# A change to a kernel

A Trainium2 kernel in raw Bass. Each change is traced through the code before it is run; then its result is given, and at the end why.

## The inputs

From the reference program:

~~~python
D_MODEL = 1024
BATCH = 1
SEQ = 1024
DEPTH = 1
GRID_W = 64
D_MIX = D_MODEL
GDN_WIDTH = D_MIX // 2
NA_WIDTH = D_MIX - GDN_WIDTH
GDN_HEAD_DIM = 128
GDN_HEADS = GDN_WIDTH // GDN_HEAD_DIM
NA_HEAD_DIM = 64
NA_HEADS = NA_WIDTH // NA_HEAD_DIM
CONV_WIDTH = 5
GDN_CHUNK = 64
GDN_CONV_CH = 3 * GDN_WIDTH
NA_WIN_R = 8
NA_WIN_C = 16
NA_QBLK_C = 16
NA_KSPAN_C = NA_QBLK_C + NA_WIN_C
D_FF = 4 * D_MODEL
DEEPNORM_ALPHA = (2 * DEPTH) ** 0.25
DEEPNORM_BETA = (8 * DEPTH) ** -0.25
LN_EPS = 1e-5
RMS_EPS = 1e-6
SPLIT_POINTS = (3 * GDN_WIDTH, 4 * GDN_WIDTH, 4 * GDN_WIDTH + 2 * GDN_HEADS, 4 * GDN_WIDTH + 4 * GDN_HEADS)
D_IN = 4 * GDN_WIDTH + 4 * GDN_HEADS + 3 * NA_WIDTH
_first_inputs = first_inputs
_narrow_inputs = first_inputs
HEAD_DIM = 64
N_HEADS = 8
N_KV_HEADS = 2
GQA_GROUP = N_HEADS // N_KV_HEADS
ATTN_WIDTH = N_HEADS * HEAD_DIM
KV_WIDTH = N_KV_HEADS * HEAD_DIM
CONV_WIDTH_2 = D_MODEL - ATTN_WIDTH
MIX_WIDTH = ATTN_WIDTH + CONV_WIDTH_2
WINDOW = 128
def setup_inputs(seed=0):
    out = dict(first_inputs(seed))
    for name, value in second_inputs(seed + 1).items():
        if name != "x":
            out[name + "_2"] = value
    for name, value in third_inputs(seed + 2).items():
        if name != "x":
            out[name + "_3"] = value
    return out
def setup_inputs(seed=0):
    import zlib
    import numpy as np
    out = dict(_drawn_inputs(seed))
    spreads = {}
    factors = {'meta_tokens_3': 5.038,
     'norm_mix_w_3': 3.19,
     'b_gate_3': 5.749,
     'gla_norm_w_3': 17.429,
     'norm_mlp_w_3': 8.0}
    for name, (base, spread) in spreads.items():
        noise = np.random.default_rng([zlib.crc32(name.encode()), seed]).standard_normal(out[name].shape)
        drawn = base * np.exp(spread * noise) if base else spread * noise
        out[name] = jnp.asarray(drawn.astype(out[name].dtype))
    for name, factor in factors.items():
        out[name] = (out[name] * factor).astype(out[name].dtype)
    return out
~~~

## The kernel

This version passes the check below. Parts that the changes do not touch are left out, as marked.

~~~python
from contextlib import ExitStack
import numpy as np
import concourse.bass as bass
from concourse import mybir
F32 = mybir.dt.float32
F32R = mybir.dt.float32r
I32 = mybir.dt.int32
ALU = mybir.AluOpType
ACT = mybir.ActivationFunctionType
AX = mybir.AxisListType
P = 128
D = 1024
DC = D // P
T = 1024
HALF = 512
# ... lines 16 to 29 left out
GRID = 64
# ... lines 31 to 39 left out
for _name, _w in [
# ... lines 41 to 44 left out
    ("mix_g_3", 8), ("b_gate", 2), ("gla_g", 1), ("conv_w_3", 12), ("mlp_g_3", 8), ("final_g", 8),
    ("eps5", 1), ("eps6", 1), ("zero", 1), ("one", 1),
]:
    PARAMS[_name] = (_n, _w)
    _n += _w
NPARAM = _n
CONSTS = {}
_n = 0
for _name, _w in [("ident", 128), ("ones", 128), ("ones_half", 128), ("fold", 64)]:
    CONSTS[_name] = (_n, _w)
    _n += _w
NCONST = _n
GDN_LEVELS = 7
def lay_consts():
    i = np.arange(P)
    c = np.zeros((P, NCONST), np.float32)
    by_name = {
        "ident": np.eye(P), "ones": np.ones((P, P)),
        "ones_half": (i[:, None] // 64) == (i[None, :] // 64),
        "fold": (i[:, None] % 64) == np.arange(64)[None, :],
    }
    for name, (first, width) in CONSTS.items():
        c[:, first:first + width] = by_name[name]
# ... lines 68 to 78 left out
def lay_gdn_levels():
    s = np.arange(P)
    out = np.zeros((P, 2, P), np.float32)
    for d in range(2):
        for l in range(GDN_LEVELS):
            b, n = 1 << l, GRID >> l
            first = P - (P >> l)
            out[:, d, first:first + n] = (s[:, None] // (2 * b) == np.arange(n)[None, :]) & (s[:, None] // b % 2 == d)
# ... lines 87 to 92 left out
def build_program(nc, g):
    ctx = ExitStack()
    with ctx:
        base = -(-nc.sbuf_base // 64) * 64
        end = nc.sbuf_usable_end // 64 * 64
        class Region:
            def __init__(self, start, stop):
                self.at, self.stop = start, stop
            def take(self, name, shape, dt=F32):
                size = -(-4 * int(np.prod(shape[1:])) // 32) * 32
                assert self.at + size <= self.stop, (name, self.at + size - self.stop)
                t = nc.alloc_sbuf_tensor_at(name, shape, dt, offset=self.at)
                self.at += size
                return t
        def sem(name):
            return ctx.enter_context(nc.semaphore(name))
        def param(name, j=0, n=1):
            return params[:, bass.ds(j + PARAMS[name][0], n)]
        def const(name):
            return consts[:, CONSTS[name][0]:CONSTS[name][0] + CONSTS[name][1]]
        keep = Region(base, end)
        x_at = keep.at
        xT = keep.take("xT", [P, DC, T])
        w_raw, w_lo, w_hi = [], [], []
        for z in range(SLOTS):
            w_lo.append(Region(keep.at, end).take(f"w_lo{z}", [P, UNIT], F32R))
# ... lines 119 to 124 stand in the diff
        a = keep.take("a", [P, 2, 2, DC, W], F32R)
        ops_end = keep.at
        a_half = (ops_end - arena) // 2
# ... lines 128 to 133 stand in the diff
        h_lo = mlp.take("h_lo", [P, RING, HALF], F32R)
        u_act = mlp.take("u_act", [P, 2, HALF])
        u_sq = mlp.take("u_sq", [P, 2, HALF])
        out_at = mlp.at
        ps = ctx.enter_context(nc.psum_tensor("ps", [P, 8, HALF], F32))
# ... lines 139 to 149 left out
        loaded = sem("loaded")
# ... lines 151 to 157 left out
        class Unit:
            def __init__(self, kind, src=None, half=0, j=0, gr=0, pool="bg", meta=False, gate=None):
                self.kind, self.src, self.half, self.j, self.gr, self.pool = kind, src, half, j, gr, pool
# ... lines 161 to 164 left out
        NV = 4
# ... lines 166 to 201 left out
        def split_dve(dve, u):
            dve.wait_ge(w_hi_done[u.z], u.turn + 1)
            nc.vector.tensor_tensor(w_lo[u.z][:, :], w_raw[u.z][:, :], w_hi[u.z][:, :].bitcast(F32),
                                    ALU.subtract).then_inc(w_split[u.z], 1)
        def passes(z):
            return (w_hi[z], 0), (w_hi[z], 1), (w_lo[z], 0)
        def unit_pe(pe, u):
# ... lines 209 to 231 left out
            if u.kind == "down":
                for k in range(FG // P):
                    if u.j == 0:
                        pe.wait_ge(hid_ready, u.first + k + 1)
# ... lines 236 to 268 left out
        def unit_act(act, u):
# ... lines 270 to 279 left out
            if u.kind == "up":
                s = u.chunk % 2
                unit_done(act, u)
                bias = param("b1", 4 * u.gr + u.j) if u.bias else 0.0
                nc.scalar.activation(u_act[:, s, :], ps[:, u.bank, :], ACT.Relu, bias=bias).then_inc(bank_free(u), 1)
# ... lines 285 to 289 left out
        def unit_dve(dve, u):
# ... lines 291 to 299 left out
            if u in last_down:
                for c in range(2):
# ... lines 302 to 305 left out
                    one = tokens(u.half)[:, 2 * u.j + c, :]
                    nc.vector.tensor_tensor(one, one, ps[:, u.bank + c, :], ALU.add).then_inc(bank_free(u) if c else tail_added, 1)
# ... lines 308 to 310 left out
            if u.kind == "down":
                unit_done(dve, u)
                two = tokens(u.half)[:, 2 * u.j:2 * u.j + 2, :]
                nc.vector.tensor_tensor(two, two, ps[:, u.bank:u.bank + 2, :], ALU.add).then_inc(bank_free(u), 1)
            if u.kind == "out":
# ... lines 316 to 318 left out
                one = xT[:, u.j, u.half * HALF:(u.half + 1) * HALF]
                nc.vector.tensor_tensor(one, one, ps[:, u.bank, :], ALU.add).then_inc(bank_free(u), 1)
# ... lines 321 to 330 left out
        def mix_split_dve(dve, h, src, turn, chunks):
            for c in chunks:
                dve.wait_ge(mix_hi[h], DC * turn + c + 1)
                nc.vector.tensor_tensor(a[:, h, 1, c, META:W], src[:, c, :], a[:, h, 0, c, META:W].bitcast(F32),
                                        ALU.subtract).then_inc(mix_ready[h], 1)
        def mix_gate(turn):
            return lambda pe, h, k: pe.wait_ge(mix_ready[h], DC * turn + k + 1)
        n_names = ["pre", "sum", "cen", "sq", "rs", "scaled", "hi", "split"]
        n_sem = [{name: sem(f"n_{name}{h}") for name in n_names} for h in range(2)]
        n_count = [{name: 0 for name in n_names} for h in range(2)]
        class Norm:
            def __init__(self, half, gamma, beta=None, eps="eps6", split=True, res=None, after=None, chained=False, scratch=None, first=False):
                self.half, self.gamma, self.beta, self.eps, self.split, self.res = half, gamma, beta, eps, split, res
                self.after, self.chained, self.x = after, chained, tokens(half)
                self.q = mixh if scratch is None else scratch
                self.rs = self.q[:, DC - 1, :]
# ... lines 347 to 353 stand in the diff
            def wait(self, eng, name, n):
                eng.wait_ge(self.s[name], self.at[name] + n)
# ... lines 356 to 362 stand in the diff
            m.wait(act, "rs", 1)
            nc.scalar.activation(m.rs, m.rs, ACT.Exp, scale=-0.5).then_inc(m.s["rs"], 1)
        def square_act(m, i):
            nc.scalar.activation(m.q[:, 4 * i:4 * i + 4, :], m.x[:, 4 * i:4 * i + 4, :], ACT.Square).then_inc(m.s["sq"], 1)
        def hi_act(act, m, c, src, bias):
            m.wait(act, "scaled", c + 1)
            if bias is None:
                nc.scalar.activation(a[:, m.half, 0, c, META:W], src, ACT.Copy).then_inc(m.s["hi"], 1)
            else:
                nc.scalar.activation(a[:, m.half, 0, c, META:W], src, ACT.Identity, bias=bias).then_inc(m.s["hi"], 1)
        def fold_dve(m):
            nc.vector.tensor_tensor(m.q[:, 0:4, :], m.q[:, 0:4, :], m.q[:, 4:8, :], ALU.add).then_inc(m.s["pre"], 1)
        def fold_on_dve(dve, m, n):
# ... lines 376 to 393 stand in the diff
        def ln_act(act, m):
            yield
            yield
            m.wait(act, "cen", 1)
# ... lines 398 to 404 left out
            for part in range(2):
                for c in range(4 * part, 4 * part + 4):
                    if m.split:
                        hi_act(act, m, c, m.x[:, c, :], param(m.beta, c))
                    else:
                        m.wait(act, "scaled", c + 1)
                        nc.scalar.activation(m.x[:, c, :], m.x[:, c, :], ACT.Identity, bias=param(m.beta, c)).then_inc(m.s["hi"], 1)
                yield
            yield
        def ln_dve(dve, m):
            m.start(dve)
            nc.vector.tensor_tensor(m.q[:, 0:4, :], m.x[:, 0:4, :], m.x[:, 4:8, :], ALU.add).then_inc(m.s["pre"], 1)
            fold_on_dve(dve, m, 1)
            yield
            m.wait(dve, "sum", 1)
            for i in range(2):
                part = m.x[:, 4 * i:4 * i + 4, :]
                nc.vector.scalar_tensor_tensor(part, ps[:, m.bank, :].unsqueeze(1).to_broadcast([P, 4, HALF]), -1.0 / D, part,
                                               op0=ALU.mult, op1=ALU.add).then_inc(m.s["cen"], 1)
            yield
# ... lines 425 to 431 stand in the diff
                x = m.x[:, c, :]
                m.wait(dve, "hi", c + 1)
                nc.vector.scalar_tensor_tensor(a[:, m.half, 1, c, META:W], x, param(m.beta, c), a[:, m.half, 0, c, META:W].bitcast(F32),
                                               op0=ALU.add, op1=ALU.subtract).then_inc(m.s["split"], 1)
# ... lines 436 to 449 left out
                    low(c)
            yield
        RMS_PARTS = [(0, 3), (3, 6), (6, 8)]
        def rms_pe(pe, m):
# ... lines 454 to 460 stand in the diff
        def rms_act(act, m):
            m.start(act)
            square_act(m, 0)
            yield
# ... lines 465 to 473 left out
        def rms_dve(dve, m):
# ... lines 475 to 478 left out
            fold_on_dve(dve, m, 1)
            yield
            yield
            def low(c):
                m.wait(dve, "hi", c + 1)
                nc.vector.tensor_tensor(a[:, m.half, 1, c, META:W], m.q[:, c % 6, :], a[:, m.half, 0, c, META:W].bitcast(F32),
                                        ALU.subtract).then_inc(m.s["split"], 1)
# ... lines 486 to 503 left out
        def last_pe(pe, m):
            for _ in range(3):
                yield
            m.wait(pe, "pre", 3)
# ... lines 508 to 510 left out
                last = nc.tensor.matmul(ps[:, m.bank, :], const("ones"), m.q[:, c, :], start=(i == 0), stop=(i == 2))
            last.then_inc(m.s["sum"], 1)
            yield
        def last_act(act, m):
            for j in range(3):
# ... lines 516 to 519 left out
                for c in range(2 * j, min(2 * j + 2, POOL_TILES)):
                    nc.scalar.activation(m.x[:, c, :], m.x[:, c, :], ACT.Copy, scale=param(m.gamma, c)).then_inc(tail_gamma[0], 1)
# ... lines 522 to 528 left out
            m.wait(act, "sum", 1)
            nc.scalar.activation(u_act[:, 0, :], ps[:, m.bank, :], ACT.Ln, bias=param(m.eps), scale=1.0 / D).then_inc(m.s["rs"], 1)
            m.wait(act, "rs", 1)
            nc.scalar.activation(u_act[:, 1, :], u_act[:, 0, :], ACT.Exp, scale=-0.5).then_inc(m.s["rs"], 1)
            nc.scalar.activation(ps[:, m.bank + 1, :], u_act[:, 0, :], ACT.Exp, scale=-0.5).then_inc(m.s["rs"], 1)
            yield
        def last_fold_dve(dve, m):
            m.wait(dve, "pre", 2)
            nc.vector.tensor_tensor(m.q[:, 0, :], m.q[:, 0, :], m.q[:, 1, :], ALU.add).then_inc(m.s["pre"], 1)
        def last_dve(dve, m):
            yield
            for j in (1, 2):
                m.wait(dve, "sq", j + 1)
                if j == 2:
                    m.wait(dve, "pre", 1)
                nc.vector.tensor_tensor(m.q[:, 0:2, :], m.q[:, 0:2, :], m.q[:, 2 * j:2 * j + 2, :], ALU.add).then_inc(m.s["pre"], 1)
# ... lines 545 to 571 left out
        main = Region(mix_end, end)
# ... lines 573 to 579 left out
        staged_at = main.at
        staged = main.take("staged", [P, T])
        n_zq = [Region(staged_at + 2048 * i, end).take(f"n_zq{i}", [P, NP, P]) for i in range(2)]
        main_tail = Region(staged_at + 4096, end)
        o_part = Region(ops_end, mix_end)
# ... lines 585 to 587 left out
        g_sqh = Region(ops_end, mix_end).take("g_sqh", [P, T], F32R)
        g_sql = Region(ops_end + 4 * T, mix_end).take("g_sql", [P, T], F32R)
        first_rows = Region(ops_end + 8 * T, mix_end)
        g_row0 = [first_rows.take(f"g_row0{d}", [P, GH, P]) for d in range(2)]
        g_dec0 = [Region(ops_end + (4 + 2 * d) * T, mix_end).take(f"g_dec0{d}", [P, GH, P]) for d in range(2)]
        g_qk0 = [Region(ops_end + (12 + 2 * d) * T, mix_end).take(f"g_qk0{d}", [P, GH, P]) for d in range(2)]
        xs = Region(x_at, x_at + 4 * DC * T)
# ... lines 595 to 601 stand in the diff
        n_mask = xs2.take("n_mask", [P, GRID])
        G_LOG, G_CUM, G_TOT, G_BETA, G_NEGDEC, G_KDEC, G_LAST, G_TMP = range(8)
        G_CUMB, G_NCUM = G_TOT, G_TMP
        def gate(i):
            return g_gates[:, i].rearrange("p d c h -> p (d c h)")
        x_res = [sem(f"x_res{h}") for h in range(2)]
        g_names = ["tap", "silu", "sq", "sum", "ln", "rs", "norm", "tr", "vt"]
        g_split = sem("g_split")
        gp = {name: sem(f"gp_{name}") for name in g_names}
        g_pads, gg_in, gg_tr, gg, gg_act, gg_sum = (sem(name) for name in ["g_pads", "gg_in", "gg_tr", "gg", "gg_act", "gg_sum"])
        tail_gamma = (gg_tr, 2)
        stored, nb_in, nb_rows, nb_done = sem("stored"), sem("nb_in"), sem("nb_rows"), sem("nb_done")
        nv_pe, nv_act = sem("nv_pe"), sem("nv_act")
        def ab1_act(act, u):
            nc.scalar.activation(g_ab[:, :], ps[0:16, u.bank:u.bank + 2, :].rearrange("p b n -> p (b n)"), ACT.Copy)\
# ... lines 617 to 623 stand in the diff
                act.wait_ge(gp["tap"], NT * u.j)
            nc.scalar.activation(g_raw[:, 2:T + 2], banks(u.bank), ACT.Copy).then_inc(bank_free(u), 1)
        def store1_act(act, u):
            if u.nth:
                act.wait_ge(stored, 16 * u.nth)
# ... lines 629 to 638 left out
        def nv1_pe(pe, u):
# ... lines 640 to 645 left out
            end = u.j == NV - 1
            for at, b in enumerate(NV_LAST if end else range(TC)):
                t0 = META + P * (b % HB)
                for k in range(2):
                    for i, (w, low) in enumerate(passes(u.z)):
                        last = nc.tensor.matmul(ps[:, b, :], a[:, b // HB, low, 2 * u.j + k, t0:t0 + P], w[:, k * HALF:(k + 1) * HALF],
                                                start=(u.j == 0 and k == 0 and i == 0), stop=(end and k == 1 and i == 2))
                if end and at < TC - 1:
                    last.then_inc(nv_pe, 1)
                if end and at == 3:
                    pe.wait_ge(nv_act, NV_LAST.index(gbank(0, 2)) + 1)
                    keys_keys(pe, 0, 0)
                if end and at == 5:
# ... lines 659 to 661 left out
        def nv1_act(act):
            for at, b in enumerate(NV_LAST):
                if at < TC - 1:
                    act.wait_ge(nv_pe, at + 1)
# ... lines 666 to 677 left out
        def conv1_dve(dve, i):
# ... lines 679 to 684 left out
            for tap in range(NT):
# ... lines 686 to 688 left out
                else:
                    dve.wait_ge(gp["tap"], NT * i + tap)
                    ins = nc.vector.scalar_tensor_tensor(out[:, :], g_raw[:, tap:tap + T], w, out[:, :], op0=ALU.mult, op1=ALU.add)
                ins.then_inc(gp["tap"], 1)
        def heads_dve(dve):
            for step in range(3 * GH + 3):
                if step < 3 * GH:
                    conv1_dve(dve, step)
                h, t = (step - 3) // 3, (step - 3) % 3
                if step >= 3 and t < 2:
                    dve.wait_ge(gp["sq"], 2 * h + t + 1)
                    nc.vector.tensor_tensor(g_sql[:, :], g_sq[:, :], g_sqh[:, :].bitcast(F32), ALU.subtract).then_inc(g_split, 1)
                h, t = (step - 4) // 3, (step - 4) % 3
                if step >= 4 and t < 2:
# ... lines 703 to 707 left out
        def square1_act(act, h, j):
            n = 2 * h + j
            if n:
                act.wait_ge(gp["sum"], n)
# ... lines 712 to 714 left out
        def rstd1_act(act, h, j):
            n = 2 * h + j
            act.wait_ge(gp["sum"], n + 1)
            if h:
                act.wait_ge(gp["norm"], n - 1)
            nc.scalar.activation(g_rs[j][:, :], banks(4), ACT.Ln, bias=param("eps6")).then_inc(gp["ln"], 1)
            act.wait_ge(gp["ln"], n + 1)
            nc.scalar.activation(g_rs[j][:, :], g_rs[j][:, :], ACT.Exp, scale=-0.5).then_inc(gp["rs"], 1)
        def heads_act(act):
            for step in range(3 * GH + 3):
                h, t = (step - 3) // 3, (step - 3) % 3
# ... lines 726 to 733 stand in the diff
                        nc.scalar.activation(g_act[h % 2][j][:, :], g_act[h % 2][j][:, :], ACT.Silu).then_inc(gp["silu"], 1)
                    act.preload_act_table_set(LOG_EXP)
                    square1_act(act, h, 0)
                if t == 1:
# ... lines 738 to 744 left out
        def heads_pe(pe):
            for step in range(3 * GH + 3):
                h, t = (step - 3) // 3, (step - 3) % 3
                if step >= 3 and t:
# ... lines 749 to 752 left out
                    for b in range(2):
                        for i, part in enumerate((g_sqh, g_sql)):
                            last = nc.tensor.matmul(ps[:, 4 + b, :], ones_r[:, :], part[:, b * HALF:(b + 1) * HALF], start=(i == 0), stop=(i == 1))
                    last.then_inc(gp["sum"], 1)
                if step >= 3 and t == 1:
# ... lines 758 to 763 left out
                    for c in range(TC):
                        last = nc.tensor.transpose(banks(6)[:, c * P:(c + 1) * P], g_act[h % 2][2][:, c * P:(c + 1) * P], const("ident"))
# ... lines 766 to 770 left out
        def gates_pe(pe):
# ... lines 772 to 774 left out
                last = nc.tensor.transpose(ps[:, 6, c * 16:(c + 1) * 16], g_ab[:, c * P:(c + 1) * P], const("ident")[0:16, 0:16])
# ... lines 776 to 780 left out
            nc.tensor.matmul(ps[:, 6, 0:64], const("ones"), gate(G_LOG), start=True, stop=True).then_inc(gg_sum, 1)
            yield
            pe.wait_ge(gg, 11)
            nc.tensor.transpose(ps[0:2 * TC * GH, 7, P:2 * P], gate(G_CUM), const("ident")).then_inc(gg_tr, 1)
            yield
        def gates_dve(dve):
            steps = [0]
            def step(ins):
# ... lines 789 to 794 left out
            bias = param("dt_bias", 0, 8).rearrange("p (d h) -> p d h", d=2)
# ... lines 796 to 817 left out
            step(nc.vector.tensor_tensor(gate(G_CUMB), gate(G_CUM), gate(G_TMP), ALU.subtract))
            step(nc.vector.tensor_scalar(gate(G_NCUM), gate(G_CUM), -1.0, None, ALU.mult))
            step(nc.vector.scalar_tensor_tensor(gate(G_NEGDEC), gate(G_NEGDEC), -1.0, gate(G_BETA), op0=ALU.mult, op1=ALU.mult))
# ... lines 821 to 823 left out
            nc.vector.memset(g_raw[:, T + 2:T + 4], 0.0).then_inc(g_pads, 1)
            yield
        def gates_act(act):
# ... lines 827 to 831 left out
            nc.scalar.activation(gate(G_TMP), gate(G_TMP), ACT.Ln, bias=param("one")).then_inc(gg_act, 1)
# ... lines 833 to 844 left out
        def front_pe(pe):
            a_half, b_half = ln_in
            def add(bank, tile, start, stop):
                return nc.tensor.matmul(ps[:, bank, :], const("ones"), tile, start=start, stop=stop)
            def squares(m, bank):
                for i in range(DC // 2):
                    m.wait(pe, "sq", i + 1)
                    for c in (2 * i, 2 * i + 1):
# ... lines 853 to 858 stand in the diff
                last = add(4, a_half.x[:, c, :], c == 0, c == DC - 1)
            last.then_inc(a_half.s["sum"], 1)
            pe.wait_ge(x_in[1][0], 16)
            for c in range(2):
                add(6, b_half.x[:, c, :], c == 0, False)
            squares(a_half, 5)
            for i in range(3):
                b_half.wait(pe, "pre", i + 1)
                last = add(6, b_half.q[:, i, :], False, i == 2)
            last.then_inc(b_half.s["sum"], 1)
# ... lines 869 to 881 left out
                        if h and k == DC - 1:
                            last.then_inc(mm_done[u.z], 1)
        def residual_act(act, m, c):
            m.wait(act, "split", c + 1)
            nc.scalar.activation(m.x[:, c, :], m.x[:, c, :], ACT.Identity, bias=resb[:, 0, c:c + 1], scale=ALPHA).then_inc(x_res[m.half], 1)
        def front_act(act):
            a_half, b_half = ln_in
            def squares(m):
                for i in range(DC // 2):
                    m.wait(act, "cen", i + 1)
                    two = slice(2 * i, 2 * i + 2)
# ... lines 893 to 898 stand in the diff
            rstd_act(act, a_half, 5, 2)
            squares(b_half)
            for c in range(2):
                high(a_half, c)
# ... lines 903 to 913 left out
        def front_dve(dve):
            a_half, b_half = ln_in
            def centre(m, bank):
                m.wait(dve, "sum", 1)
# ... lines 918 to 921 left out
            def low(m, c):
                m.wait(dve, "hi", c + 1)
                nc.vector.scalar_tensor_tensor(a[:, m.half, 1, c, META:W], m.x[:, c, :], param(m.beta, c), a[:, m.half, 0, c, META:W].bitcast(F32),
                                               op0=ALU.add, op1=ALU.subtract).then_inc(m.s["split"], 1)
            centre(a_half, 4)
            for i in range(3):
                dve.wait_ge(x_in[1][i + 1], 16)
                nc.vector.tensor_tensor(b_half.q[:, i, :], b_half.x[:, 2 * i + 2, :], b_half.x[:, 2 * i + 3, :], ALU.add).then_inc(b_half.s["pre"], 1)
# ... lines 930 to 974 left out
        go = {name: sem(f"go_{name}") for name in ["sq", "sum", "ln", "rs", "norm", "end"]}
# ... lines 976 to 1009 left out
        def quads(d):
            first = GRID * d + 32 * d
# ... lines 1012 to 1015 left out
        def lev_mask(l, d):
            n = GRID >> l
            first = P - (P >> l)
# ... lines 1019 to 1033 left out
        def identity_act(act, d):
            nc.scalar.activation(g_Dt[d][:, :, :], const("ident").unsqueeze(1).to_broadcast([P, GH, P]), ACT.Copy).then_inc(gs["ident"], 1)
        def first_level(dve, n, d):
# ... lines 1037 to 1043 left out
            dve.wait_ge(gs["ident"], once(n, d))
            dve.wait_ge(gs["lev"], level(n, d, 0))
            part = halves(g_Dt[d][:, :, :], 0, 1 - d)
            nc.vector.tensor_tensor(part, part, halves(g_gu[d][:, :, :], 0, 1 - d), ALU.subtract).then_inc(gs["Dt"], 1)
# ... lines 1048 to 1089 left out
                    last = nc.tensor.transpose(pbank(b)[:, h, :], src[:, h, :], const("ident"))
# ... lines 1091 to 1198 left out
        def gdn_dve(dve):
# ... lines 1200 to 1202 left out
            for n, s in gdn_slots():
# ... lines 1204 to 1229 left out
                if 1 <= s <= 12 and s % 2 == 0 and n >= 0:
                    if l == NL - 1:
                        dve.wait_ge(gs["X"], upper(n, 1, l))
                    for d in range(2):
                        dve.wait_ge(gs["X"], upper(n, d, l))
                        for part, pairs in quarters(l) if l < NL - 1 else [(side(d), slice(0, 1))]:
                            block = halves(g_Dt[d][:, :, :], l, 1 - d)[part, :, pairs]
                            ins = nc.vector.tensor_tensor(block, block, halves(pbank(gbank(d, 2)), l, 1 - d)[part, :, pairs], ALU.subtract)
                        ins.then_inc(gs["Dt"], 1)
                if s in (2, 4) and 0 < n < TC:
# ... lines 1240 to 1242 left out
                    for h in range(GH):
                        ins = nc.vector.scalar_tensor_tensor(g_S[d][:, h, :], g_S[d][:, h, :], gcol(G_LAST, m, d, h),
                                                             pbank(gbank(d, 0))[:, h, :], op0=ALU.mult, op1=ALU.add)
                    ins.then_inc(gs["S"], 1)
                if s in (7, 9) and n > 0:
# ... lines 1248 to 1250 left out
                    for h in range(GH):
                        ins = nc.vector.scalar_tensor_tensor(g_R[d][:, h, :], pbank(gbank(d, 0))[:, h, :], gcol(G_NEGDEC, n, d, h),
# ... lines 1253 to 1263 left out
        def gdn_pool(pool):
            pool.wait_ge(gg_in, 32)
            pool.wait_ge(gp["norm"], 2 * GH)
            for d in range(2):
                pool.wait_ge(row_in[d], 16)
                nc.gpsimd.tensor_tensor(g_dec0[d][:, :, :], gmask(d, 2), rows_of(0, d), ALU.subtract).then_inc(gs["t1"], 1)
            for d in range(2):
                nc.gpsimd.tensor_tensor(g_qk0[d][:, :, :], rows_of(0, d), gmask(d, 1), ALU.add).then_inc(gs["t0"], 1)
            for n in range(TC):
# ... lines 1273 to 1279 left out
                if n + 1 < TC:
                    for d in range(2):
                        pool.wait_ge(row_in[d], 16 * (n + 2))
                        pool.wait_ge(gs["A"], once(n, d))
                        nc.gpsimd.tensor_tensor(g_dec[d][:, :, :], gmask(d, 2), rows_of(n + 1, d), ALU.subtract).then_inc(gs["t1"], 1)
# ... lines 1285 to 1328 left out
                    last = nc.tensor.transpose(ps[:, 6 + c % 2, t * P:(t + 1) * P], n_s[:, c, t * P:(t + 1) * P], const("ident"))
# ... lines 1330 to 1371 left out
                                last = nc.tensor.matmul(ps[part, 7, c * GRID:(c + 1) * GRID], n_z[part, c, :], const("fold")[part, :],
                                                        start=True, stop=True)
                        last.then_inc(na["f"], 1)
                yield
        def na_act(act):
# ... lines 1377 to 1386 left out
            for i in range(GDN_STEPS):
                for k, p in na_rows(i):
# ... lines 1389 to 1405 left out
                    if p == 10:
# ... lines 1407 to 1410 left out
                        nc.scalar.activation(n_small[:, N_R, :], n_small[:, N_R, :], ACT.Exp, scale=-0.5).then_inc(na["r"], 1)
# ... lines 1412 to 1424 left out
        def na_dve(dve):
            def biased(k, c):
# ... lines 1427 to 1429 left out
                for j, (t0, t1, _, dr) in enumerate(spans(k)):
                    bias = n_bias[:, c, dr:dr + (t1 - t0) // GRID, :].rearrange("p r x -> p (r x)")
# ... lines 1432 to 1466 left out
        OUT_FIRST = 14 * (TC // 2 + 1)
        def out_at_slot(n, s):
            pieces = []
            for i in range(IN_LOOP):
                at = 14 * n + s - OUT_FIRST - 7 * i
# ... lines 1472 to 1483 left out
        def out_sum(pe, i, bank):
            pe.wait_ge(go["sq"], i + 1)
            nc.tensor.matmul(ps[:, bank, :], const("ones"), four(squares(i)), start=True, stop=True).then_inc(go["sum"], 1)
        def out_rs(act, i, bank):
            act.wait_ge(go["sum"], i + 1)
            nc.scalar.activation(four(squares(i)), ps[:, bank, :], ACT.Ln, bias=param("eps6"), scale=1.0 / P).then_inc(go["ln"], 1)
            act.wait_ge(go["ln"], i + 1)
            nc.scalar.activation(squares(i), squares(i), ACT.Exp, scale=-0.5).then_inc(go["rs"], 1)
        def out_norm(dve, i):
# ... lines 1493 to 1497 left out
            nc.vector.tensor_tensor(part, part, g_qT[:, :, toks(OUT_CHUNKS[i])], ALU.mult).then_inc(go["end"], 1)
# ... lines 1499 to 1532 left out
        def mix1_lo(dve, h, places):
            for i in places:
                c = MIX_ORDER[i]
                dve.wait_ge(mix_hi[h], i + 1)
                nc.vector.tensor_tensor(a[:, h, 1, c, META:W], mixT[:, c, h * HALF:(h + 1) * HALF], a[:, h, 0, c, META:W].bitcast(F32),
                                        ALU.subtract).then_inc(mix_ready[h], 1)
# ... lines 1539 to 1546 left out
        def end1_act(act):
# ... lines 1548 to 1553 left out
            act.wait_ge(go["end"], 6)
# ... lines 1555 to 1561 left out
        def late1_act(act):
# ... lines 1563 to 1569 left out
            act.wait_ge(go["end"], 8)
# ... lines 1571 to 1684 left out
        (sq_sq, sq_raw, sq_sum, sq_ln, sq_rs, sq_done) = (sem(f"sq_{name}") for name in ["sq", "raw", "sum", "ln", "rs", "done"])
# ... lines 1686 to 1693 left out
        def t5_pool(pool):
            pool.wait_ge(go["end"], TC)
# ... lines 1696 to 1725 left out
        def hist2_act(act, h):
            if h:
                act.wait_ge(sa["end"], sa0["end"] + HB)
# ... lines 1729 to 1766 left out
        def v2_act(act, u):
            nc.scalar.activation(s_vT[u.half][:, :], ps[:, u.bank, :], ACT.Copy).then_inc(bank_free(u), 1)
# ... lines 1769 to 1771 left out
                last = nc.tensor.transpose(ps[:, u.bank, c * P:(c + 1) * P], s_vT[u.half][:, c * P:(c + 1) * P], const("ident"))
# ... lines 1773 to 1783 left out
                nc.tensor.matmul(ps[:, qks2[h][i].bank + 1, :], const("ones_half"), mixh[:, i % 2, :], start=True, stop=True)\
                    .then_inc(sq_sum, 1)
                yield
        def norm2_act(act, h):
            for i in range(NQK):
# ... lines 1789 to 1793 left out
                nc.scalar.activation(rs, ps[:, qks2[h][i].bank + 1, :], ACT.Ln, bias=param("eps6"), scale=1.0 / HD).then_inc(sq_ln, 1)
                act.wait_ge(sq_ln, n + 1)
                nc.scalar.activation(rs, rs, ACT.Exp, scale=-0.5).then_inc(sq_rs, 1)
# ... lines 1797 to 1820 left out
        def swa_pe(pe, h):
            w = s_w[h]
            def turn(b, c):
                pe.wait_ge(sa["p"], sa0["p"] + HQ * b + 2 * c + 2)
                first = 1 if b == 0 else 0
# ... lines 1826 to 1830 left out
            def weigh(b, n, c):
                pe.wait_ge(sa["ptc"], sa0["ptc"] + 4 * b + c + 1)
                first = 1 if b == 0 else 0
# ... lines 1834 to 1846 left out
            for n in range(HB):
# ... lines 1848 to 1873 left out
                if n:
                    pe.wait_ge(sa["end"], sa0["end"] + b)
# ... lines 1876 to 1885 left out
        def swa_act(act, h):
# ... lines 1887 to 1899 left out
            for n in range(HB):
# ... lines 1901 to 1916 left out
                nc.scalar.activation(s_small[:, S_R, 0:1], s_small[:, S_LN, 0:1], ACT.Exp, scale=-0.5).then_inc(sa["r"], 1)
# ... lines 1918 to 1920 left out
        def swa_dve(dve, h):
            w = s_w[h]
            sinks = param("sinks", 0, HQ)
            def outputs(b, n):
                dve.wait_ge(sa["o"], sa0["o"] + b + 1)
                nc.vector.tensor_tensor(mixh[:, 0:4, n * P:(n + 1) * P], ps[:, 7, :].rearrange("p (c x) -> p c x", c=4),
                                        param("attn_g", 0, 4).unsqueeze(2).to_broadcast([P, 4, P]), ALU.mult).then_inc(sa["end"], 1)
            for n in range(HB):
                b = HB * h + n
                ks = keys_of(b)
                for c in range(4):
                    dve.wait_ge(sa["s"], sa0["s"] + 4 * b + c + 1)
                    out, bias = (t[:, 4 * (c // 2):4 * (c // 2) + 4, ks].rearrange("p (j v) x -> p j v x", v=2)[:, :, c % 2, :]
                                 for t in (w["s"], s_bias))
                    scores = ps[:, 4 + c // 2 + 2 * (c % 2), :].rearrange("p (j x) -> p j x", j=2)[:, :, ks]
                    nc.vector.scalar_tensor_tensor(out, scores, float(HD) ** -0.5, bias, op0=ALU.mult, op1=ALU.add).then_inc(sa["sc"], 1)
# ... lines 1937 to 1941 left out
                nc.vector.tensor_tensor(s_small[:, S_SINK, :], sinks, s_small[:, S_MAX, :], ALU.subtract).then_inc(sa["neg"], 1)
# ... lines 1943 to 1969 left out
        def cnorm_pe(pe, h):
            def add(bank):
                nc.tensor.matmul(ps[:, bank, :], const("ones"), c_w[h][:, 0, :], start=True, stop=True).then_inc(cn["sum"], 1)
            yield
            pe.wait_ge(sa["sc"], sa0["sc"] + 4 * HB * (h + 1))
            pe.wait_ge(cn["pre"], cn0["pre"] + 6 * h + 2)
# ... lines 1976 to 1978 left out
            pe.wait_ge(cn["pre"], cn0["pre"] + 6 * h + 4)
# ... lines 1980 to 1983 left out
            pe.wait_ge(cn["pre"], cn0["pre"] + 6 * h + 6)
# ... lines 1985 to 1987 left out
        def cnorm_act(act, h):
            y = mixh[:, CC:, :]
            def rstd(i):
                act.wait_ge(cn["sum"], cn0["sum"] + 3 * h + 2 + i)
                nc.scalar.activation(c_rs[h][:, :], ps[:, 6 - i, :], ACT.Ln, bias=param("eps6"), scale=1.0 / CW).then_inc(cn["ln"], 1)
                act.wait_ge(cn["ln"], cn0["ln"] + 2 * h + i + 1)
                nc.scalar.activation(c_rs[h][:, :], c_rs[h][:, :], ACT.Exp, scale=-0.5).then_inc(cn["rstd"], 1)
# ... lines 1995 to 2001 left out
            for j in range(CC):
                act.wait_ge(cn["norm"], cn0["norm"] + CC * h + j + 1)
                nc.scalar.activation(y[:, j, :], y[:, j, :], ACT.Silu, bias=param("cln_b", j)).then_inc(cn["silu"], 1)
# ... lines 2005 to 2010 left out
            act.wait_ge(sa["end"], sa0["end"] + HB * (h + 1))
# ... lines 2012 to 2015 left out
            for j in range(CC):
                act.wait_ge(cn["end"], cn0["end"] + CC * h + j + 1)
                mix_split_act(act, h, mixh, [CC + j])
            yield
        def cnorm_dve(dve, h):
            y = mixh[:, CC:, :]
            def fold(n):
                nc.vector.tensor_tensor(c_w[h][:, 0:2, :], c_w[h][:, 0:2, :], c_w[h][:, 2:4, :], ALU.add).then_inc(cn["pre"], 1)
                fold_two(n)
            def fold_two(n):
                dve.wait_ge(cn["pre"], cn0["pre"] + 6 * h + 2 * n + 1)
                nc.vector.tensor_tensor(c_w[h][:, 0, :], c_w[h][:, 0, :], c_w[h][:, 1, :], ALU.add).then_inc(cn["pre"], 1)
            dve.wait_ge(c_tap, CC * CK * (h + 1))
            nc.vector.tensor_tensor(c_w[h][:, 0:2, :], y[:, 0:2, :], y[:, 2:4, :], ALU.add).then_inc(cn["pre"], 1)
            fold_two(0)
            yield
            dve.wait_ge(cn["sum"], cn0["sum"] + 3 * h + 1)
# ... lines 2033 to 2048 left out
            for j in range(CC):
                nc.vector.scalar_tensor_tensor(y[:, j, :], y[:, j, :], param("cout_g", j), c_rs[h][:, :], op0=ALU.mult, op1=ALU.mult)\
                    .then_inc(cn["end"], 1)
# ... lines 2052 to 2056 left out
        LP, LK, LV = 2, 64, P
# ... lines 2058 to 2077 left out
        first = Region(vt_at, lop.stop)
# ... lines 2079 to 2108 left out
        def gla_pool(pool):
            pool.wait_ge(sa["end"], sa0["end"] + 2 * HB)
# ... lines 2111 to 2119 left out
                last = nc.tensor.matmul(ps[:, 6, 0:META], const("ones"), m_sq[:, c, :], start=(c == 0), stop=(c == DC - 1))
# ... lines 2121 to 2123 left out
        def meta_act(act):
# ... lines 2125 to 2128 left out
            nc.scalar.activation(m_rs[:, :], ps[:, 6, 0:META], ACT.Ln, bias=param("eps6"), scale=1.0 / D).then_inc(meta, 1)
            act.wait_ge(meta, 3)
            nc.scalar.activation(m_rs[:, :], m_rs[:, :], ACT.Exp, scale=-0.5).then_inc(meta, 1)
# ... lines 2132 to 2136 left out
        def meta_dve(dve):
# ... lines 2138 to 2146 left out
            nc.vector.tensor_tensor(a[:, 0, 1, :, 0:META], m_y[:, :, :], a[:, 0, 0, :, 0:META].bitcast(F32), ALU.subtract).then_inc(meta, 1)
# ... lines 2148 to 2164 left out
        def wg3_act(act, u):
            nc.scalar.activation(view3(u, l_t[:, u.j, :]), unit_out(u), ACT.Identity, bias=param("b_gate", u.j)).then_inc(bank_free(u), 1)
# ... lines 2167 to 2191 left out
        def b3_dve(dve, u):
            unit_done(dve, u)
            y = mixh[:, CC + u.j, :]
            dve.wait_ge(k_tap, SK * (CC * u.half + u.j) + SK)
# ... lines 2196 to 2208 left out
                last = nc.tensor.transpose(ps[:, u.bank, c * P:(c + 1) * P], l_vf[:, u.j % 2, c * P:(c + 1) * P], const("ident"))
            if u.meta:
                last = nc.tensor.transpose(ps[0:META, u.bank + 1, 0:P], l_v16[:, u.j, :], const("ident"))
            return last
        def vt3_act(act, u):
            if u.j == 0:
                for e in bs3[u.half]:
                    own_free(act, e)
                act.wait_ge(l_scan, 2 * u.half + 2)
# ... lines 2218 to 2221 left out
        def k3_act(act, u):
            if u.j == 0:
                act.wait_ge(l_scan, 2 * u.half + 2)
# ... lines 2225 to 2236 left out
        def gate3_act(act, h):
# ... lines 2238 to 2243 left out
            nc.scalar.activation(l_a[:, :, s], l_a[:, :, s], ACT.Ln, bias=param("one")).then_inc(l_gate, 1)
            yield
            yield
        def gate3_dve(dve, h):
# ... lines 2248 to 2254 left out
            nc.vector.scalar_tensor_tensor(l_t[:, :, s], l_t[:, :, s], 0.0, l_a[:, :, s], op0=ALU.min, op1=ALU.subtract).then_inc(l_gate, 1)
# ... lines 2256 to 2260 left out
                    ins = nc.vector.tensor_tensor_scan(l_b[:, j, t0:t1], const("ones")[:, 0:t1 - t0], l_t[:, j, t0:t1], 0.0,
                                                       ALU.mult, ALU.add)
# ... lines 2263 to 2281 left out
        def state_act(act):
# ... lines 2283 to 2285 left out
            nc.scalar.activation(ke[:, :, 0:META], ke[:, :, 0:META], ACT.Exp, scale=GATE).then_inc(l_meta, 1)
# ... lines 2287 to 2398 left out
        def gla_dve(dve, h):
            w = l_w[h]
            scale = float(LK) ** -0.5
            def finish(n, c):
# ... lines 2403 to 2406 left out
                for j in range(LP):
                    for i in range(2):
                        rows = slice(LK * i, LK * i + LK)
                        ins = nc.vector.scalar_tensor_tensor(l_S[rows, j, :], l_S[rows, j, :], l_small[rows, L_LAST, j:j + 1],
                                                             ps[rows, 6 + j, i * LV:(i + 1) * LV], op0=ALU.mult, op1=ALU.add)
                ins.then_inc(gl["end"], 1)
            def away(n, b, l):
# ... lines 2414 to 2419 left out
                for j in range(LP):
                    view = b[:, j, :].rearrange("p (n x) -> p n x", x=2 * m)
                    r = view[:, :, m - 1:m].to_broadcast([P, P // (2 * m), 2 * m])
                    ins = nc.vector.tensor_tensor(e[:, j, :].rearrange("p (n x) -> p n x", x=2 * m), view, r, ALU.subtract)
# ... lines 2424 to 2481 left out
                last = nc.tensor.matmul(ps[:, 4 + i, :], const("ones"), l_w[h]["sq"][:, i, :], start=True, stop=True)
# ... lines 2483 to 2527 left out
        def mlp_half(name, h, bias=False):
# ... lines 2529 to 2625 left out
        def norm_segment(key, m, bank=4):
# ... lines 2627 to 2731 left out
        one = [(u, ()) for u in proj1]
# ... lines 2733 to 2881 left out
def kernel(**inputs):
# ... lines 2883 to 2901 left out
    def first(w):
# ... lines 2903 to 2911 left out
    def paired(v):
        v = np.asarray(v)
        first = v[:512].reshape((2, 4, 64) + v.shape[1:]).swapaxes(0, 1).reshape(v[:512].shape)
        return np.concatenate([first, v[512:]], 0)
    def third(w):
        q, kk, v, gg, r, b, c, x = np.split(np.asarray(w), np.cumsum([256, 256, 512, 512, 16, 512, 512]), 1)
        one = lambda t, j: t[:, j * P:(j + 1) * P]
        parts = [np.pad(r, ((0, 0), (0, P - 16)))]
# ... lines 2920 to 2966 left out
~~~

## The check

Each version is built for the chip and then run in the instruction-level simulator with its race detector on. The run must end, and the outputs must be finite and agree with the reference within bounds. A version can fail by a data race, a semaphore race, a deadlock, NaN or inf, wrong values, a read of memory that it has not written, or a refusal by the build. The simulator fills memory that was never written with NaN and refuses most reads of bytes that still belong to an earlier tile. The race detector takes semaphore waits and drains, with what follows from them, as order. Queue order serves between TensorE's matmuls and transposes, except in the row-tile case below; on another engine it does not order a compute instruction's write after an earlier compute instruction's read, whatever the distance. It also counts as data races, when nothing orders them, two engines on one PSUM bank and 32-partition quadrant, reads included; two matmuls from different row tiles of one tiling mode into one bank and quadrant; and two Pool instructions in which different Q7 cores both read or both write the same 16 partitions, the cores being counted from each operand's start partition. A wait on an engine's compute instruction covers its earlier compute instructions. Most reads of SBUF or PSUM bytes last written under another tensor's name are refused, padding included.

## Change 1, to the kernel above

~~~diff
--- before.py
+++ after.py
@@ -119,6 +119,7 @@
             w_raw.append(keep.take(f"w_raw{z}", [P, UNIT]))
             w_hi.append(keep.take(f"w_hi{z}", [P, UNIT], F32R))
         params = keep.take("params", [P, NPARAM])
+        ones_r = Region(keep.at + 4 * CONSTS["ones"][0], end).take("ones_r", [P, P], F32R)
         consts = keep.take("consts", [P, NCONST])
         resb = keep.take("resb", [P, 2, DC])
         arena = keep.at
@@ -128,6 +129,7 @@
         mix_end = ops_end + DC * T * 4
         mixT = Region(ops_end, mix_end).take("mixT", [P, DC, T])
         mlp = Region(ops_end, end)
+        mixh_r = Region(mlp.at, end).take("mixh_r", [P, DC, HALF], F32R)
         mixh = mlp.take("mixh", [P, DC, HALF])
         norm_b = Region(mlp.at, end).take("norm_b", [P, DC, HALF])
         h_hi = mlp.take("h_hi", [P, RING, HALF], F32R)
@@ -347,7 +349,7 @@
                 self.s, c = n_sem[half], n_count[half]
                 self.at = dict(c)
                 shift = beta is not None
-                pre, parts = (3 * half, DC // 2) if first else (6 if shift else 3, 2)
+                pre, parts = (3 * half, DC // 2) if first else (10 if shift else 5, 2)
                 for name, n in [("pre", pre), ("sum", 2 if shift else 1), ("cen", parts if shift else 0), ("sq", parts),
                                 ("rs", 2), ("scaled", DC), ("hi", DC if split or shift else 0), ("split", DC if split else 0)]:
                     c[name] += n
@@ -356,7 +358,8 @@
             def gate(self):
                 return lambda pe, h, k: pe.wait_ge(self.s["split"], self.at["split"] + k + 1)
         def sums(pe, m, bank):
-            nc.tensor.matmul(ps[:, bank, :], const("ones"), m.q[:, 0, :], start=True, stop=True).then_inc(m.s["sum"], 1)
+            nc.tensor.matmul(ps[:, bank, :], ones_r[:, :], mixh_r[:, 2, :], start=True, stop=False)
+            nc.tensor.matmul(ps[:, bank, :], ones_r[:, :], mixh_r[:, 3, :], start=False, stop=True).then_inc(m.s["sum"], 1)
         def rstd_act(act, m, bank, nth):
             m.wait(act, "sum", nth)
             nc.scalar.activation(m.rs, ps[:, bank, :], ACT.Ln, bias=param(m.eps), scale=1.0 / D).then_inc(m.s["rs"], 1)
@@ -376,18 +379,22 @@
             m.wait(dve, "pre", n)
             nc.vector.tensor_tensor(m.q[:, 0:2, :], m.q[:, 0:2, :], m.q[:, 2:4, :], ALU.add).then_inc(m.s["pre"], 1)
             m.wait(dve, "pre", n + 1)
-            nc.vector.tensor_tensor(m.q[:, 0, :], m.q[:, 0, :], m.q[:, 1, :], ALU.add).then_inc(m.s["pre"], 1)
+            nc.vector.tensor_tensor(mixh_r[:, 2, :], m.q[:, 0, :], m.q[:, 1, :], ALU.add).then_inc(m.s["pre"], 1)
+            m.wait(dve, "pre", n + 2)
+            nc.vector.tensor_tensor(m.q[:, 0, :], m.q[:, 0, :], mixh_r[:, 2, :].bitcast(F32), ALU.subtract).then_inc(m.s["pre"], 1)
+            m.wait(dve, "pre", n + 3)
+            nc.vector.tensor_tensor(mixh_r[:, 3, :], m.q[:, 0, :], m.q[:, 1, :], ALU.add).then_inc(m.s["pre"], 1)
         def scale_dve(m, c, out):
             nc.vector.scalar_tensor_tensor(out, m.x[:, c, :], param(m.gamma, c), m.rs, op0=ALU.mult, op1=ALU.mult)\
                 .then_inc(m.s["scaled"], 1)
         LN_STEPS, RMS_STEPS = 8, 7
         def ln_pe(pe, m):
             yield
-            m.wait(pe, "pre", 3)
+            m.wait(pe, "pre", 5)
             sums(pe, m, m.bank)
             for _ in range(3):
                 yield
-            m.wait(pe, "pre", 6)
+            m.wait(pe, "pre", 10)
             sums(pe, m, m.bank + 1)
             for _ in range(4):
                 yield
@@ -425,7 +432,7 @@
             yield
             m.wait(dve, "sq", 2)
             fold_dve(m)
-            fold_on_dve(dve, m, 4)
+            fold_on_dve(dve, m, 6)
             yield
             yield
             def low(c):
@@ -454,7 +461,7 @@
             yield
             yield
             yield
-            m.wait(pe, "pre", 3)
+            m.wait(pe, "pre", 5)
             sums(pe, m, m.bank)
             for _ in range(4):
                 yield
@@ -595,7 +602,6 @@
         g_raw = xs.take("g_raw", [P, T + 4])
         g_act = [[xs.take(f"g_act{i}{j}", [P, T]) for j in range(3)] for i in range(2)]
         g_bytok = xs.take("g_bytok", [2 * TC * GH, P])
-        ones_r = xs.take("ones_r", [P, P], F32R)
         xs2 = Region(x_at, x_at + 4 * DC * T)
         n_k = xs2.take("n_k", [P, NP, T])
         n_bias = xs2.take("n_bias", [P, NP, 2 * KR - 1, GRID])
@@ -617,7 +623,7 @@
                 .then_inc(bank_free(u), 1)
         def cv1_act(act, u):
             if u.j == 0:
-                act.wait_ge(g_pads, 1)
+                act.wait_ge(g_pads, 2)
                 for h in range(2):
                     act.wait_ge(x_landed[h], 32)
             else:
@@ -726,8 +732,6 @@
                 if step < 3:
                     yield
                     continue
-                if step == 3:
-                    nc.scalar.activation(ones_r[:, :], const("ones"), ACT.Copy)
                 if t == 0:
                     for j in range(3):
                         act.wait_ge(gp["tap"], NT * (3 * h + j + 1))
@@ -853,6 +857,7 @@
                         last = add(bank, m.q[:, c, :], c == 0, c == DC - 1)
                 last.then_inc(m.s["sum"], 1)
             pe.wait_ge(loaded, 32)
+            pe.wait_ge(g_pads, 1)
             for c in range(DC):
                 if c % 2 == 0:
                     pe.wait_ge(x_in[0][c // 2], 16)
@@ -893,6 +898,8 @@
                     nc.scalar.activation(m.q[:, two, :], m.x[:, two, :], ACT.Square).then_inc(m.s["sq"], 1)
             def high(m, c):
                 hi_act(act, m, c, m.x[:, c, :], param("ln_in_b", c))
+            act.wait_ge(loaded, 32)
+            nc.scalar.activation(ones_r[:, :], const("ones"), ACT.Copy).then_inc(g_pads, 1)
             squares(a_half)
             for u in early1:
                 split_act(act, u)
~~~

### Trace

1. The hunks in order.
   - `ones_r` becomes `Region(keep.at + 4 * CONSTS["ones"][0], end).take("ones_r", [P, P], F32R)`, inside the bytes of `consts`.
   - `mixh_r`, F32R, is laid over `mixh`.
   - The `pre` count of a norm goes from 6/3 to 10/5.
   - `sums` becomes two F32R matmuls over `mixh_r[:, 2]` and `mixh_r[:, 3]`, one increment of `sum`.
   - `fold_on_dve` gains three outputs: high part, remainder, low part. `ln_pe` waits 5 and 10, `ln_dve` passes 6, and `rms_pe` waits 5.
   - The old `ones_r` in `xs` goes.
   - `cv1_act` waits `g_pads` 2.
   - The copy into `ones_r` leaves `heads_act`.
   - `front_pe` waits `g_pads` 1.
   - `front_act` waits `loaded` 32, copies into `ones_r` and increments `g_pads`.

2. Placement of `ones_r`. `CONSTS` is built in the order ident 128, ones 128, ones_half 128, fold 64, so `CONSTS["ones"]` is (128, 128). The offset is `keep.at` + 512 bytes, and the size is 4 * 128 = 512 bytes. `consts` is then taken at the same `keep.at`, because the separate `Region` does not move `keep`. So `ones_r` covers bytes 512 to 1023 of `consts`, which is exactly `const("ones")`. It does not touch ident or ones_half. Total space does not grow. The build already takes overlapping tensors (`w_lo` over `w_raw`), so the placement is not refused for overlap.

3. Legality of the copy. `nc.scalar.activation(ones_r[:, :], const("ones"), ACT.Copy)` reads and writes the same 512 bytes per partition with the same step, in SBUF. ScalarE reads and writes SBUF. Each element is read at the address where its result goes, and 1.0 survives the rounding to F32R. The source was filled by a load covered by `act.wait_ge(loaded, 32)`. The copy itself reads bytes under the name `consts`, which last wrote them. It closes.

4. Ordering of the copy against PE. Question: can a PE read of the ones run while ACT writes them? `front_pe` has `pe.wait_ge(loaded, 32)` and then `pe.wait_ge(g_pads, 1)` before its first `add`. ACT increments `g_pads` on the copy, so the matmuls come after it. In `gates_dve` the other increment is the memset of `g_raw[:, T + 2:T + 4]`. The gates work on `g_ab` copied from a projection, and those projections come behind the front norm on PE. So the memset cannot supply the first increment ahead of the copy, and `cv1_act` needs both, hence 2. No semaphore race shows in the printed lines.

5. Names on the `ones_r` bytes. After step 4 the last write to bytes 512 to 1023 of `consts` is under the name `ones_r`. Who reads them next, and under which name? `front_pe` defines `add` as `nc.tensor.matmul(ps[:, bank, :], const("ones"), tile, ...)`, and `const` returns `consts[:, 128:256]`. Its first call is `last = add(4, a_half.x[:, c, :], c == 0, c == DC - 1)` with c = 0, after the `g_pads` wait. That matmul reads through `consts` bytes last written under `ones_r`. The check states that most reads of bytes last written under another tensor's name are refused. Nothing rewrites those bytes through `consts` between the copy and the matmul: the load was before it, by the `loaded` wait. The values are equal to 1.0 in both forms, but the rule is about the name. This suspicion does not close.

6. How often it recurs. The same read stands in `gates_pe` (`const("ones"), gate(G_LOG)`), `out_sum`, `cnorm_pe`, `meta` (`const("ones"), m_sq[:, c, :]`), `last_pe`, and in DVE's `tensor_tensor_scan(l_b..., const("ones")[:, 0:t1 - t0], ...)`. None was changed to `ones_r[:, :].bitcast(F32)`. By contrast, the passing code reads F32R copies as float through `.bitcast(F32)` of the same tensor, as in `w_hi[u.z][:, :].bitcast(F32)`.

7. The new folds. For rms, `fold_dve` makes `pre` 1. `fold_on_dve(dve, m, 1)` waits 1 and gives 2. It waits 2 and writes `mixh_r[:, 2]` for 3, waits 3 and writes the remainder into `m.q[:, 0]` for 4, then waits 4 and writes `mixh_r[:, 3]` for 5. PE waits 5. For layer norm, the first sum ends at 5, `fold_dve` gives 6, and `fold_on_dve(dve, m, 6)` waits 6, 7, 8, 9 and ends at 10. PE waits 10. The counts agree with `pre` 10 and 5.

8. Hazards of the folds. Slots 2 and 3 are read by the fold that reaches `pre` n+1, and slot 2 is overwritten only after `m.wait(dve, "pre", n + 1)`. Slot 3 is written after n+3. The remainder overwrites slot 0 after the wait for n+2, which covers the read of slot 0. The Trainium skill says that a Vector read after write on the same engine is not safe without a semaphore, and every such pair here has one. Later squares over slots 0 to 3 follow `cen`, which follows `sum`. The rms scaling uses `rs`, which follows `sum`.

9. Names in the folds. `mixh_r[:, 2]` is read back as `mixh_r[:, 2, :].bitcast(F32)`, and PE reads slots 2 and 3 as `mixh_r`. The printed next uses of slots 2 and 3 as `m.q` begin with writes: the squares, the first fold of `ln_dve` and the scaled rows. If `scratch` were not `mixh` in a norm that uses `sums`, the hard-coded `mixh_r` would matter. The calls that pass `scratch` are left out, so nothing is taken from it.

10. The arithmetic. Let s = q0 + q1. The high part is s rounded, the remainder is q0 - high, and the low part is remainder + q1. High plus low then restores s closely, and the two matmuls open with `start=True`, `start=False` in one bank, in program order on TensorE. The Trainium skill says that a matmul with `first_mm` clears and overwrites, and one without it accumulates where the bit is set. Both operands are F32R in SBUF. The values close.

11. The last norm. `last_dve` and `last_fold_dve` still make 3 increments while the count reserves 5. The wait is still `m.wait(pe, "pre", 3)`, relative to the start of that norm. Only a later norm on that half would notice, and this is the final one by name.

12. Weighing. Counts, order and arithmetic close. What stays open is the alias in `consts`. The first matmul of `front_pe` reads `const("ones")` after ACT has rewritten those bytes as `ones_r`, and the new `g_pads` wait makes this order certain on every schedule. It is met at the very start of the program, before any fold. The forecast is a refused read of bytes that belong to another tensor.

Verdict before the run: it reads memory that it has not written, or goes out of bounds (chance of passing: 8 in 100).

### Result

The version read memory that it had not written, or went out of bounds.

~~~text
RuntimeError: Attempt to read data for sbuf tensor consts_64 (id: 21) accessed memory that's potentially conflicting with
  - ones_r_63 (line 104, 
~~~

## Trying a fix

Step 5 found it: the message's read of `consts_64` is the `const("ones")` read, conflicting with `ones_r_63`; the cut text ends at line 104. Every later reader named in step 6 needs the `ones_r` name. Changing `const` once also covers left-out callers, without taking more space.

~~~diff
--- before.py
+++ after.py
@@ -110,4 +110,6 @@
             return params[:, bass.ds(j + PARAMS[name][0], n)]
         def const(name):
+            if name == "ones":
+                return ones_r[:, :].bitcast(F32)
             return consts[:, CONSTS[name][0]:CONSTS[name][0] + CONSTS[name][1]]
         keep = Region(base, end)
@@ -900,5 +902,5 @@
                 hi_act(act, m, c, m.x[:, c, :], param("ln_in_b", c))
             act.wait_ge(loaded, 32)
-            nc.scalar.activation(ones_r[:, :], const("ones"), ACT.Copy).then_inc(g_pads, 1)
+            nc.scalar.activation(ones_r[:, :], consts[:, CONSTS["ones"][0]:CONSTS["ones"][0] + P], ACT.Copy).then_inc(g_pads, 1)
             squares(a_half)
             for u in early1:
~~~

The copy alone reads the loaded bytes as `consts`; all users of `const("ones")` then read them as `ones_r`, and PE's first use waits for the copy. The other constants keep their own bytes and name, and no space is added. Risks are a left-out early reader, a left-out wait on `g_pads`, or a mixed name between `mixh` and `mixh_r` that the early refusal hid. The printed counts agree, so a pass is likely. Chance of passing: 83 in 100.

The patched version passed the check.

The run confirms the renamed view: the check now passes, though the patched version was not run on a chip. The copy and its readers still touch the same bytes with the same values and order, so the patch only quiets the check. It gives up no part of the change and no space. "The printed counts agree" is not true of the last norm, which reserves 5 increments of `pre` and makes 3. Neither hunk was tested alone.

## Why change 1 failed

The deciding rule comes from the check: most reads of bytes last written under another tensor's name are refused, even when the values are equal. Before the change, `ones_r` lay in `xs`, apart from `consts`, so the bytes of `const("ones")` kept the name under which they were loaded.

Only the checker objects, as far as the code shows: the copy writes 1.0 over 1.0 at the same addresses, and `g_pads` orders PE's first printed read after it.

The trace in hindsight. The forecast was right, and by the real cause; step 5 decided it. Step 2's 512 bytes at offset 512 recount correctly, as do the 5 and 10 of step 7 and the 3 of step 11. One slip, without effect: step 1 says `fold_on_dve` "gains three outputs"; it goes from two instructions to four, a gain of two, since the high part replaces the old sum. Step 4 rests partly on left-out lines for the place of the `g_pads` memset; the patched version keeps that scheme and passes, so the doubt is settled for the check. The split folds and `mixh_r` of steps 7 to 10 also stand unchanged in the patched version. The trace named no second fault, and the run showed none.

To carry over. When one tensor is written over bytes of another, such as a rounded copy over its constant, list every later read of those bytes through the old name that comes before the old name writes them again; under this check, even equal values do not excuse reading bytes last written under the other name.
